# A change to a kernel

A Trainium2 kernel in raw Bass. Each change is traced through the code before it is run; then its result is given, and at the end why.

## The inputs

From the reference program:

~~~python
D_MODEL = 1024
BATCH = 1
SEQ = 1024
DEPTH = 1
DEC_BATCH = 8
DEC_SEQ = 8
PAST_LEN = 8192
PAGE_SIZE = 128
CONV_DIM = D_MODEL // 2
CONV_W = 3
GLA_HEADS = 4
GLA_DK = D_MODEL // 2
GLA_DV = D_MODEL
GLA_HEAD_K = GLA_DK // GLA_HEADS
GLA_HEAD_V = GLA_DV // GLA_HEADS
GLA_GATE_RANK = 16
GLA_GATE_TAU = 16.0
GLA_CHUNK = 16
PEER_HEADS = 8
PEER_NKEYS = 128
PEER_EXPERTS = PEER_NKEYS * PEER_NKEYS
PEER_QDIM = 256
PEER_HALF = PEER_QDIM // 2
PEER_TOPK = 16
PEER_BLOCK = 128
N_MOD = 6
EPS = 1e-6
IN_SIZES = (CONV_DIM, CONV_DIM, CONV_DIM, GLA_DK, GLA_DK, GLA_DV, GLA_DV, D_MODEL, D_MODEL, GLA_GATE_RANK)
W_IN_COLS = sum(IN_SIZES)
kernel_name = "hybrid_conv_gla_peer_decoder_step"
_drawn_inputs = setup_inputs
def setup_inputs(seed: int = 0) -> dict:
    key = jax.random.key(seed)
    ks = jax.random.split(key, 26)
    def nrm(k, shape, scale):
        return jax.random.normal(k, shape, jnp.float32) * scale
    def gain(k, width):
        return 1.0 + nrm(k, (DEPTH, width), 0.05)
    return {
        'x_prompt': nrm(ks[0], (BATCH, SEQ, D_MODEL), 1.0),
        'x_sample': nrm(ks[1], (DEC_BATCH, DEC_SEQ, D_MODEL), 1.0),
        'c_prompt': nrm(ks[2], (BATCH, D_MODEL), 1.0),
        'c_sample': nrm(ks[3], (DEC_BATCH, D_MODEL), 1.0),
        'state_conv': nrm(ks[4], (DEPTH, DEC_BATCH, CONV_W - 1, CONV_DIM), 1.0),
        'state_gla': nrm(ks[5], (DEPTH, DEC_BATCH, GLA_HEADS, GLA_HEAD_K, GLA_HEAD_V), 1.0),
        'norm_mix_pre': gain(ks[6], D_MODEL),
        'norm_mix_post': gain(ks[7], D_MODEL),
        'norm_ffn_pre': gain(ks[8], D_MODEL),
        'norm_ffn_post': gain(ks[9], D_MODEL),
        'w_ada': nrm(ks[10], (DEPTH, D_MODEL, N_MOD * D_MODEL), 0.5 * D_MODEL ** -0.5),
        'b_ada': nrm(ks[11], (DEPTH, N_MOD * D_MODEL), 0.02),
        'w_in': nrm(ks[12], (DEPTH, D_MODEL, W_IN_COLS), D_MODEL ** -0.5),
        'conv_w': nrm(ks[13], (DEPTH, CONV_W, CONV_DIM), CONV_W ** -0.5),
        'conv_b': nrm(ks[14], (DEPTH, CONV_DIM), 0.02),
        'w_alpha': nrm(ks[15], (DEPTH, GLA_GATE_RANK, GLA_DK), GLA_GATE_RANK ** -0.5),
        'b_alpha': nrm(ks[16], (DEPTH, GLA_DK), 0.1),
        'gla_norm_w': gain(ks[17], GLA_DV),
        'w_proj_a': nrm(ks[18], (DEPTH, CONV_DIM, D_MODEL), CONV_DIM ** -0.5),
        'w_proj_b': nrm(ks[19], (DEPTH, GLA_DV, D_MODEL), GLA_DV ** -0.5),
        'w_out': nrm(ks[20], (DEPTH, D_MODEL, D_MODEL), D_MODEL ** -0.5),
        'peer_wq': nrm(ks[21], (DEPTH, D_MODEL, PEER_HEADS * PEER_QDIM), D_MODEL ** -0.5),
        'peer_subkeys': nrm(ks[22], (DEPTH, PEER_HEADS, 2, PEER_NKEYS, PEER_HALF), PEER_HALF ** -0.5),
        'peer_u': nrm(ks[23], (DEPTH, PEER_EXPERTS, D_MODEL), D_MODEL ** -0.5),
        'peer_v': nrm(ks[24], (DEPTH, PEER_EXPERTS, D_MODEL), PEER_HEADS ** -0.5),
    }
def setup_inputs(seed=0):
    import zlib
    import numpy as np
    out = dict(_drawn_inputs(seed))
    spreads = {}
    factors = {'norm_ffn_post': 3.907, 'conv_b': 2.772}
    for name, (base, spread) in spreads.items():
        noise = np.random.default_rng([zlib.crc32(name.encode()), seed]).standard_normal(out[name].shape)
        drawn = base * np.exp(spread * noise) if base else spread * noise
        out[name] = __import__('jax').numpy.asarray(drawn.astype(out[name].dtype))
    for name, factor in factors.items():
        out[name] = (out[name] * factor).astype(out[name].dtype)
    return out
~~~

## The kernel

This version passes the check below. Parts that the changes do not touch are left out, as marked.

~~~python
import numpy as np
import concourse.bass as bass
from concourse import mybir
from concourse.alu_op_type import AluOpType as ALU
from contextlib import ExitStack
F32 = mybir.dt.float32
F32R = mybir.dt.float32r
BF16 = mybir.dt.bfloat16
U32 = mybir.dt.uint32
ACT = mybir.ActivationFunctionType
AX = mybir.AxisListType
P = 128
D = 1024
KD = D // P
SEQ = 1024
NSEQ, LSEQ = 8, 8
T = SEQ + NSEQ * LSEQ
# ... lines 18 to 24 left out
H, DK, DV = 4, 128, 256
RANK = 16
TAU = 16.0
LV = 7
PH, NK, TOPK = 8, 128, 16
HK = PH * TOPK
GR = 32
EPS = 1e-6
LOWEST = -3.0e38
ORDER = (0, 1, NT - 1) + tuple(range(2, NT - 1))
EARLY = 2 * P
LATE = EARLY + NSEQ * LSEQ
NROW = 4
GATE1, GAIN2, SHIFT2, GATE2 = range(NROW)
class Steps:
    def __init__(self, eng, sem, base=0):
        self.eng, self.sem, self.base, self.n = eng, sem, base, 0
# ... lines 42 to 47 left out
def rows(t):
# ... lines 49 to 53 left out
def chunk_masks():
    sums = np.zeros((2, LV + 2, P, P), np.float32)
    pairs = np.zeros((2, LV + 1, P, P), np.float32)
# ... lines 57 to 69 left out
        pairs[kind, LV] = ok & (i == j)
    return sums.transpose(2, 0, 1, 3).copy(), pairs.transpose(2, 0, 1, 3).copy()
class Scope:
    def __init__(self, nc, name):
        self.nc, self.name, self.tensors, self.engines, self.sems = nc, name, ExitStack(), ExitStack(), []
# ... lines 75 to 82 left out
    def sb(self, name, shape, dt=F32):
        return self.tensors.enter_context(self.nc.sbuf_tensor(f"{self.name}_{name}", shape, dt))
# ... lines 85 to 92 left out
    for bank, (t0, n) in zip(banks, TB):
# ... lines 94 to 110 left out
def norm_sums(nc, pe, s, ones, sq, banks, chunks=range(KD)):
    for k in chunks:
        pe.wait_ge(s["squared"], k + 1)
        for bank, (t0, n) in zip(banks, TB):
# ... lines 115 to 117 left out
def norm_roots(nc, act, s, banks, root, eps, width=D, base=0):
    for bank, (t0, n) in zip(banks, TB):
        nc.scalar.activation(root[:, t0:t0 + n], bank[:, 0:n], ACT.Ln, bias=eps[:, 0:1],
                             scale=1.0 / width).then_inc(s["logged"], 1)
    act.wait_ge(s["logged"], base + len(TB))
    nc.scalar.activation(root[:, :], root[:, :], ACT.Exp, scale=-0.5).then_inc(s["rooted"], 1)
def norm_sems(sc, tag=""):
    return {n: sc.sem(tag + n) for n in ("squared", "summed", "logged", "rooted")}
# ... lines 126 to 137 left out
def condition_phase(nc, A, G):
    with Scope(nc, "cond") as sc:
# ... lines 140 to 142 left out
        h_hi, h_lo = G["h_hi"], G["h_lo"]
# ... lines 144 to 152 left out
        root = sc.sb("root", [P, T])
        tmp = sc.sb("tmp", [P, T])
# ... lines 155 to 158 left out
        sig, silu, w_used, r_out, t_mm, mod_out, own, ready, done, high, low = (sc.sem(n) for n in (
# ... lines 160 to 166 left out
        def _(sp):
# ... lines 168 to 175 left out
            for q in range(NROW):
                sp.wait_ge(row_out, q + 1)
                sp.dma_start(A["rows"][q], lines[:, q, :]).then_inc(kept, 16)
            for k in range(KD):
                sp.wait_ge(done, k + 1)
                for part in PARTS:
                    sp.dma_start(A["h1"][part.index, :, k, 0:part.n], x[:, k, part.first:part.first + part.n]).then_inc(kept, 16)
            sp.wait_ge(kept, 16 * (NROW + KD * len(PARTS)))
        @block.gpsimd
        def _(pool):
            nc.gpsimd.memset(G["ones"][:, :], 1.0).then_inc(ready, 1)
            nc.gpsimd.memset(G["eps"][:, :], EPS).then_inc(ready, 1)
            nc.gpsimd.memset(G["one"][:, :], 1.0).then_inc(ready, 1)
            nc.gpsimd.memset(G["ident"][:, :], 0.0).then_inc(ready, 1)
# ... lines 190 to 196 stand in the diff
                nc.gpsimd.tensor_tensor(h_lo[:, k, :], x[:, k, :], h_hi[:, k, :].bitcast(F32), ALU.subtract)
        @block.scalar
        def _(act):
            act.wait_ge(small_in, 48)
            nc.scalar.activation(sc_c[:], c[:], ACT.Sigmoid).then_inc(sig, 1)
            for n in range(NL):
# ... lines 203 to 205 left out
                nc.scalar.activation(rows_mod[:, n % 2, :], PS[0:NC, n % 2, 0:WN], ACT.Copy).then_inc(r_out, 1)
# ... lines 207 to 212 left out
            for q in range(NROW):
                act.wait_ge(row_mm, q + 1)
                first = 2 * (q % 2)
                nc.scalar.activation(lines[:, q, :], PS[0:NC, first:first + 2, :].rearrange("c b d -> c (b d)"),
                                     ACT.Copy).then_inc(row_out, 1)
            for k in range(KD):
                act.wait_ge(done, k + 1)
                nc.scalar.activation(h_hi[:, k, :], x[:, k, :], ACT.Copy).then_inc(high, 1)
# ... lines 221 to 251 left out
                    last = nc.tensor.transpose(PS[0:NC, first + k // 4, k % 4 * P:(k % 4 + 1) * P], src[:, k, :], G["ident"][:, :])
# ... lines 253 to 276 left out
def heads_phase(nc, A, G):
    with Scope(nc, "gla") as sc:
# ... lines 279 to 281 left out
        h_hi, h_lo, PS = G["h_hi"], G["h_lo"], G["PS"]
# ... lines 283 to 285 left out
        low = sc.sb("low", [RANK + 1, NT * P])
# ... lines 287 to 307 left out
        sums, pairs = sc.sb("sums", [P, LV + 2, P], F32R), sc.sb("pairs", [P, LV + 1, P])
# ... lines 309 to 321 left out
        bank = lambda b: PS[:, b]
# ... lines 323 to 463 left out
                    nc.tensor.transpose(PS[:, 5, 0:DK], K[:, LV, :], G["ident"][:, :]).then_inc(M["t_mm"], 1)
# ... lines 465 to 499 left out
                        last = nc.tensor.matmul(PS[:, 3 + b, 0:n], G["ones"][:, :], src[:, t0:t0 + n],
                                                start=(e == 0), stop=(e == 1))
                last.then_inc(M["sums"], 1)
        @block.scalar
        def _(act):
# ... lines 505 to 509 left out
            with act.Fori(0, H) as i:
                for b, (t0, n) in enumerate(TB):
                    act.wait_ge(M["q_mm"], 3 * i + 1 + b)
                    nc.scalar.activation(q[:, t0:t0 + n], PS[:, b, 0:n], ACT.Copy,
                                         scale=float(DK) ** -0.5).then_inc(M["q_out"], 1)
# ... lines 515 to 523 left out
                    steps(nc.scalar.activation(part, part, ACT.Ln, bias=G["one"][0:n, 0:1]))
# ... lines 525 to 570 left out
        def _(dve):
# ... lines 572 to 579 left out
            with dve.Fori(0, H) as i:
# ... lines 581 to 646 left out
                for s in range(NSEQ):
                    dve.wait_ge(M["st_mm"], NST * i + NT + s)
                    nc.vector.scalar_tensor_tensor(out=Ss[:, s, :], in0=Ss[:, s, :],
                                                   scalar=Et[:, LV, (s + 1) * LSEQ - 1:(s + 1) * LSEQ],
                                                   in1=PS[:, 7 if s % 2 else 4, 0:DV], op0=ALU.mult,
                                                   op1=ALU.add).then_inc(M["st_out"], 1)
# ... lines 653 to 656 left out
                for e in range(2):
                    step(nc.vector.tensor_tensor(r[:, e, :], r[:, e, :], sg[:, e, :], ALU.mult))
                    nc.vector.scalar_tensor_tensor(out=o[:, e, :], in0=o[:, e, :], scalar=gnorm[:, bass.ds(2 * i + e, 1)],
                                                   in1=r[:, e, :], op0=ALU.mult, op1=ALU.mult).then_inc(M["normed"], 1)
# ... lines 661 to 664 left out
FRONT = 4
class Part:
    def __init__(self, index, first, last):
        self.index, self.tiles = index, range(first, last)
        self.rows = [rows(ORDER[u]) for u in self.tiles]
        self.at = [sum(self.rows[:i]) for i in range(len(self.rows))]
        self.n = sum(self.rows)
        self.samples = NT - 1 in ORDER[first:last]
        self.prompt = self.n - TAIL * self.samples
# ... lines 674 to 680 stand in the diff
        self.landed = [sc.sem(f"w_in{b}") for b in range(raws)]
        self.high, self.low, self.used = sc.sem("w_high"), sc.sem("w_low"), sc.sem("w_used")
    def bring(self, sp, i):
        if i < len(self.sources):
            if i >= self.raws:
                sp.wait_ge(self.low, i - self.raws + 1)
            src = self.sources[i]
            sp.dma_start(self.raw[:, i % self.raws, 0:src.shape[1]], src).then_inc(self.landed[i % self.raws], 16)
    def make_high(self, nc, act, i):
        if i < len(self.sources):
            nk = self.sources[i].shape[1]
            act.wait_ge(self.landed[i % self.raws], 16 * (i // self.raws) + 16)
            if i >= self.pairs:
                act.wait_ge(self.used, i - self.pairs + 1)
            nc.scalar.activation(self.hi[:, i % self.pairs, 0:nk], self.raw[:, i % self.raws, 0:nk], ACT.Copy).then_inc(self.high, 1)
    def make_low(self, nc, pool, i):
        if i < len(self.sources):
            nk = self.sources[i].shape[1]
            pool.wait_ge(self.high, i + 1)
            nc.gpsimd.tensor_tensor(self.lo[:, i % self.pairs, 0:nk], self.raw[:, i % self.raws, 0:nk],
                                    self.hi[:, i % self.pairs, 0:nk].bitcast(F32), ALU.subtract).then_inc(self.low, 1)
    def start(self, nc, sp=None, act=None, pool=None):
# ... lines 703 to 721 left out
class Halves:
    def __init__(self, sc, tag, chunks, n, source, group, slots=2):
        self.groups, self.group, self.slots, self.source = chunks // group, group, slots, source
        self.raw = sc.sb(f"{tag}_raw", [P, slots, group, n])
        self.hi, self.lo = sc.sb(f"{tag}_hi", [P, chunks, n], F32R), sc.sb(f"{tag}_lo", [P, chunks, n], F32R)
        self.landed = [sc.sem(f"{tag}_in{b}") for b in range(slots)]
        self.high, self.low = sc.sem(f"{tag}_high"), sc.sem(f"{tag}_low")
    def lows(self, k):
        return k // self.group + 1
    def fetch(self, sp, g):
        if g >= self.slots:
            sp.wait_ge(self.low, g - self.slots + 1)
        sp.dma_start(self.raw[:, g % self.slots], self.source(g)).then_inc(self.landed[g % self.slots], 16)
    def make_high(self, nc, act, g):
        here = slice(g * self.group, (g + 1) * self.group)
        act.wait_ge(self.landed[g % self.slots], 16 * (g // self.slots + 1))
        nc.scalar.activation(self.hi[:, here, :], self.raw[:, g % self.slots], ACT.Copy).then_inc(self.high, 1)
    def make_low(self, nc, dve, g):
        here = slice(g * self.group, (g + 1) * self.group)
        dve.wait_ge(self.high, g + 1)
# ... lines 742 to 748 stand in the diff
        self.idx, self.gate = sc.sb("idx", [P, NT, P], U32), sc.sb("gate", [P, NT, P])
        self.zw = sc.sb("zw", [P, self.NZ * BT, 2 * GR - 1])
        self.halves, self.pre = sc.sb("halves", [P, self.ND, 2, BT]), sc.sb("pre", [P, self.ND, BT])
        self.ge = sc.sb("ge", [P, self.ND, BT])
        self.hT = sc.sb("hT", [3 * GR, self.NH, D], BF16)
        self.sel, self.sel_in = sc.sb("sel", [3 * GR, GR], BF16), sc.sb("sel_in", [3 * GR, GR])
        self.y = sc.sb("y", [P, D])
        names = "sel_in ready idx_set h_spread dotted summed gelled weighed v_mm y_out y_saved".split()
        self.M = {n: sc.sem(n) for n in names}
        self.uv_in = [sc.sem(f"uv_in{b}") for b in range(self.NUV)]
        self.h_in = [sc.sem(f"h_in{b}") for b in range(self.NH)]
        self.tokens = []
        self.groups = []
        for u in range(NT):
            g = rows(ORDER[u]) // GR
            self.groups += [(u, j) for j in range(g)]
            self.tokens += [(u, c, j) for c in range(GR) for j in range(g)]
        self.before = [next(n for n, k in enumerate(self.tokens) if k[0] == u) for u in range(NT)] + [T]
        self.last_of = {g: max(n for n, k in enumerate(self.tokens) if (k[0], k[2]) == g) for g in self.groups}
        self.h_at = [max([self.before[u] - 24, 0] + ([self.last_of[self.groups[g - self.NH]] + 1] if g >= self.NH else []))
                     for g, (u, j) in enumerate(self.groups)]
        assert all(self.h_at[g] <= self.before[u] + j for g, (u, j) in enumerate(self.groups))
        assert self.h_at == sorted(self.h_at)
        self.at = {e: 0 for e in ("pool", "pe", "act", "dve", "sp")}
        self.loaded = 0
        self.ready_tiles = set()
# ... lines 775 to 777 left out
        self.at[engine] = max(first, upto)
        return range(first, upto)
    def fetch(self, pool, upto):
        for n in self.steps("pool", upto + self.AHEAD if upto else 0):
            u, c, j = self.tokens[n]
            if n == self.before[u]:
                pool.wait_ge(self.M["idx_set"], u + 1)
            if n >= self.NUV:
                pool.wait_ge(self.M["v_mm"], (n - self.NUV) // BT + 1)
            at = j * GR + c
            self.nc.gpsimd.indirect_dma_start(out=self.uv[:, n % self.NUV, :], out_offset=None, in_=self.A["uv"],
                                              in_offset=bass.IndirectOffsetOnAxis(ap=self.idx[:, u, at:at + 1], axis=0)
                                              ).then_inc(self.uv_in[n % self.NUV], 16)
# ... lines 791 to 824 left out
    def gelu(self, act, upto):
        nc, M = self.nc, self.M
        for n in self.steps("act", upto):
            u = self.tokens[n][0]
            if n % BT == BT - 1:
                q = n // BT
                act.wait_ge(M["summed"], q + 1)
                if q >= self.ND:
                    act.wait_ge(M["weighed"], q - self.ND + 1)
                nc.scalar.activation(self.ge[:, q % self.ND, :], self.pre[:, q % self.ND, :], ACT.Gelu_apprx_tanh).then_inc(M["gelled"], 1)
            if u and n == self.before[u] + 2:
                self.emptied(act, u - 1)
        if self.at["act"] == T and upto >= T:
            self.emptied(act, NT - 1)
# ... lines 839 to 844 left out
    def dots(self, dve, upto):
        nc, M, PS = self.nc, self.M, self.PS
        for n in self.steps("dve", upto):
            q, e = n // BT, n % BT
            s, d = n % self.NUV, (n // BT) % self.ND
            dve.wait_ge(self.uv_in[s], 16 * (n // self.NUV) + 16)
            if e == 0 and q >= self.ND:
                dve.wait_ge(M["gelled"], q - self.ND + 1)
            for f in range(2):
                dve.wait_ge(M["h_spread"], 2 * n + f + 1)
                part = self.uv[:, s, f * 512:(f + 1) * 512]
                nc.vector.tensor_tensor_reduce(part, part, PS[:, f, :], 1.0, 0.0, ALU.mult, ALU.add,
                                               self.halves[:, d, f, e:e + 1]).then_inc(M["dotted"], 1)
                if f == 0 and e == 0 and q:
                    self.weigh(dve, q - 1)
            if e == BT - 1:
                dve.wait_ge(M["dotted"], 2 * n + 2)
                nc.vector.tensor_tensor(self.pre[:, d, :], self.halves[:, d, 0, :], self.halves[:, d, 1, :],
                                        ALU.add).then_inc(M["summed"], 1)
        if self.at["dve"] == T and upto >= T:
            self.weigh(dve, T // BT - 1)
# ... lines 866 to 876 left out
    def turn(self, sp, upto):
        nc, M, A = self.nc, self.M, self.A
        for n in self.steps("sp", upto):
            u = self.tokens[n][0]
            while self.loaded < len(self.groups) and self.h_at[self.loaded] <= n:
                g = self.loaded
                t, j = self.groups[g]
                assert t in self.ready_tiles
                if g >= self.NH:
                    sp.wait_ge(M["h_spread"], 2 * self.last_of[self.groups[g - self.NH]] + 2)
                for piece in range(3):
                    sp.dma_start(self.hT[piece * GR:(piece + 1) * GR, g % self.NH, :],
                                 A["pieces"][t, piece, j * GR:(j + 1) * GR, :]).then_inc(self.h_in[g % self.NH], 16)
                self.loaded += 1
            if u and n == self.before[u] + 4:
                m = rows(ORDER[u - 1])
                sp.wait_ge(M["y_out"], u)
                sp.dma_start(A["y"][u - 1, 0:m, :], self.y[0:m, :]).then_inc(M["y_saved"], 16)
class Turns:
    def __init__(self, lo, hi, steps):
        self.lo, self.hi, self.steps = lo, hi, steps
    def before(self):
        return self.upto(-1)
# ... lines 900 to 902 left out
        a, b = self.upto(j - 1), self.upto(j)
        return (2 * a + (2 * (b - a) * k + nk - 1) // nk) / 2
def mix_phase(nc, A, G, part, gat, w, w0, a_in, lo, hi):
# ... lines 906 to 912 stand in the diff
        us = sc.sb("us", [P, NSEQ, CW - 1 + LSEQ]) if part.samples else None
        sig = sc.sb("sig", [P, 2, 2, n])
        taps, cbias = sc.sb("taps", [P, CW, CC]), sc.sb("cbias", [P, CC])
        past, last_s = sc.sb("past", [P, CC, NSEQ, CW - 1]), sc.sb("last_s", [P, CC, NSEQ, CW - 1])
        carry = G["carry"]
        small_in, a_out, v_out, own, tails, kept = (sc.sem(q) for q in "small_in a_out v_out own tails kept".split())
        s_saved = [sc.sem(f"s_saved{b}") for b in range(2)]
        block = sc.block()
        bank = lambda j: PS[:, FRONT + j % 4, 0:n]
        by_act = lambda j: j >= NCONV or j % 3 == 0
        acts = lambda j: sum(by_act(i) for i in range(j + 1))
        vecs = lambda j: sum(not by_act(i) for i in range(j + 1))
# ... lines 925 to 937 stand in the diff
                if j >= NCONV and (j - NCONV) % 2:
                    d = (j - NCONV) // 2
                    sp.wait_ge(a_out, acts(j))
                    sp.dma_start(A["sig"][part.index, d, :, :, 0:n], sig[:, d % 2]).then_inc(s_saved[d % 2], 16)
# ... lines 942 to 945 left out
            if part.index == len(BLOCKS) - 1:
                sp.wait_ge(tails, CC)
                sp.dma_start(A["out_conv_p"], carry[:]).then_inc(kept, 16)
                sp.wait_ge(kept, 16)
            for b in range(2):
# ... lines 951 to 959 stand in the diff
        @block.tensor
        def _(pe):
            gat.spread(pe, turns.before())
            for j in range(NJ):
                if j >= 4 and by_act(j - 4):
                    pe.wait_ge(a_out, acts(j - 4))
                elif j >= 4:
                    pe.wait_ge(v_out, vecs(j - 4))
# ... lines 968 to 978 stand in the diff
                    act.wait_ge(w.used, w0 + j + 1)
                    if j < NCONV:
                        if j:
                            act.wait_ge(v_out, vecs(j - 2))
                        nc.scalar.activation(cg[:, :], bank(j), ACT.Copy).then_inc(a_out, 1)
                    else:
# ... lines 985 to 997 stand in the diff
                gat.dots(dve, turns.upto(j))
                c = j // 3
                if j < NCONV and j % 3 == 1:
                    if part.index:
# ... lines 1002 to 1004 left out
                    dve.wait_ge(a_out, acts(j - 1))
# ... lines 1006 to 1027 left out
                if j < NCONV and j % 3 == 2:
                    dve.wait_ge(w.used, w0 + j + 1)
                    nc.vector.tensor_tensor(a_in[:, c, :], y[:, :], bank(j), ALU.mult).then_inc(v_out, 1)
                    dve.wait_ge(v_out, vecs(j))
class Resident:
    def __init__(self, sc, tag, chunks, n, raw):
        self.chunks, self.raw = chunks, raw
        self.hi, self.lo = sc.sb(f"{tag}_hi", [P, chunks, n], F32R), sc.sb(f"{tag}_lo", [P, chunks, n], F32R)
        self.high, self.low = sc.sem(f"{tag}_high"), sc.sem(f"{tag}_low")
    def lows(self, k):
        return 1
    def make_high(self, nc, act):
        nc.scalar.activation(self.hi[:], self.raw[:], ACT.Copy).then_inc(self.high, 1)
    def make_low(self, nc, dve):
        dve.wait_ge(self.high, 1)
        nc.vector.tensor_tensor(self.lo[:], self.raw[:], self.hi[:].bitcast(F32), ALU.subtract).then_inc(self.low, 1)
def merge_phase(nc, A, G, part, gat, w, w0, a_in, lo, hi):
# ... lines 1045 to 1054 stand in the diff
        block = sc.block()
        bank = lambda j: PS[:, FRONT + j % 4, 0:n]
        turns = Turns(lo, hi, NJ)
        @block.sync
# ... lines 1059 to 1078 stand in the diff
                sp.wait_ge(saved[b], 16 * KD // 2)
        @block.gpsimd
        def _(pool):
            gat.fetch(pool, turns.before())
            for j in range(NJ):
                gat.fetch(pool, turns.upto(j))
                w.make_low(nc, pool, w0 + j + w.pairs)
        @block.tensor
        def _(pe):
            gat.spread(pe, turns.before())
            for j in range(NJ):
                if j >= 4:
                    pe.wait_ge(part_out, j - 3)
# ... lines 1092 to 1122 stand in the diff
        nt, WC = len(part.tiles), 256
        x = Halves(sc, "x", KD, n, lambda g: A["merged"][part.index, :, 4 * g:4 * g + 4, 0:n], 4)
        m_out = sc.sem("m_out")
        block = sc.block()
        NQ = D // WC
        NJ = NQ * nt
        assert w0 % 2 == 0 and w.pairs % 2 == 0
        bank = lambda j: PS[0:part.rows[j % nt], FRONT + j % 4, 0:WC]
        turns = Turns(lo, hi, NJ)
# ... lines 1132 to 1150 left out
        def _(pe):
            gat.spread(pe, turns.before())
            for j in range(NJ):
                q, i = divmod(j, nt)
                tok = slice(part.at[i], part.at[i] + part.rows[i])
                if j >= 4:
                    pe.wait_ge(m_out, j - 3)
                pe.wait_ge(w.low, w0 + 2 * q + 2)
                at = (w0 + 2 * q) % w.pairs
                for k in range(KD):
                    pe.wait_ge(x.low, x.lows(k))
# ... lines 1162 to 1164 left out
                    last = nc.tensor.matmul(bank(j), x.lo[:, k, tok], w_hi, start=False, stop=(k == KD - 1))
                    if k == KD - 1:
                        last.then_inc(G["m_mm"], 1)
                        if i == nt - 1:
                            pe.wait_ge(G["m_mm"], part.m_before + j + 1)
                            pe.sem_inc(w.used, 2)
# ... lines 1171 to 1192 stand in the diff
    with Scope(nc, f"norm{part.index}") as sc:
        PS, nt = G["PS"], len(part.tiles)
        R = part.rows
        x = sc.sb("x", [P, nt, D])
# ... lines 1197 to 1203 stand in the diff
        gb_in, squared, logged, rooted, own, x2_done, h2_done = (sc.sem(q) for q in (
            "gb_in squared logged rooted own x2_done h2_done").split())
        x_in = [sc.sem(f"x_in{i}") for i in range(nt)]
        one, two, three, four, x2_saved, p_saved, t_mm, t_out, t_saved = (sc.sem(q) for q in (
            "one two three four x2_saved p_saved t_mm t_out t_saved").split())
# ... lines 1209 to 1211 left out
        rowsof = lambda i, q: (gs if sample[i] else gb)[0:R[i], q, :]
        second = lambda i: m_rows[0:R[i], i, :]
        turns = Turns(lo, hi, NJ)
        @block.sync
        def _(sp):
            for i, u in enumerate(part.tiles):
                sp.dma_start(x[0:R[i], i, :], A["x_rows"][u, 0:R[i], :]).then_inc(x_in[i], 16)
                if i == 0:
                    sp.dma_start(gb[:], A["rows"][0:3, 0:1, :].rearrange("q c d -> c q d").broadcast_to([P, 3, D])).then_inc(gb_in, 16)
# ... lines 1221 to 1270 left out
        def _(act):
            def roots(q, i):
                act.wait_ge(squared, q * nt + i + 1)
                nc.scalar.activation(root[0:R[i], q, i:i + 1], ss[0:R[i], q, i:i + 1], ACT.Ln, bias=G["eps"][0:R[i], 0:1],
                                     scale=1.0 / D).then_inc(logged, 1)
# ... lines 1276 to 1278 left out
            for j in range(NJ):
# ... lines 1280 to 1283 left out
                else:
                    act.wait_ge(h2_done, i + 1)
# ... lines 1286 to 1288 left out
                    nc.scalar.activation(first[0:R[i], :], x[0:R[i], i, :], ACT.Copy).then_inc(one, 1)
                    for e in range(2):
# ... lines 1291 to 1293 left out
                        nc.scalar.activation(hT[:, 4 * e:4 * e + 4, 0:R[i]],
                                             PS[:, FRONT + 2 * (i % 2) + e, :].rearrange("p (k t) -> p k t", k=4)[:, :, 0:R[i]],
                                             ACT.Copy).then_inc(t_out, 1)
                    act.wait_ge(two, i + 1)
                    nc.scalar.activation(third[0:R[i], :], second(i), ACT.Copy).then_inc(three, 1)
        @block.vector
        def _(dve):
            step = Steps(dve, own)
            if part.samples:
                step(nc.vector.memset(hT[:], 0.0), G["cleared"])
            gat.dots(dve, turns.before())
            for j in range(NJ):
                gat.dots(dve, turns.upto(j))
# ... lines 1307 to 1315 stand in the diff
                    dve.wait_ge(rooted, i + 1)
                    step(nc.vector.scalar_tensor_tensor(out=here, in0=here, scalar=root[0:m, 0, i:i + 1], in1=rowsof(i, GATE1),
                                                        op0=ALU.mult, op1=ALU.mult))
# ... lines 1319 to 1343 stand in the diff
        block = sc.block()
        N = 2 * PH
        NJ = N + 2
        whole = [i for i in range(nt) if R[i] == P]
        sides = 1 + part.samples
        turns = Turns(lo, hi, NJ)
        h = Turned(h_hi, h_lo, low, nt)
# ... lines 1351 to 1357 stand in the diff
                gat.turn(sp, turns.upto(j))
                if j < N:
                    w.bring(sp, w0 + j + w.pairs)
        @block.gpsimd
        def _(pool):
            gat.fetch(pool, turns.before())
# ... lines 1364 to 1368 left out
        def _(pe):
            gat.spread(pe, turns.before())
            for j in range(NJ):
# ... lines 1372 to 1377 left out
                if 1 <= j <= N:
# ... lines 1379 to 1384 left out
                    for t in range(nt):
                        last = nc.tensor.matmul(PS[0:R[t], FRONT + 2 + i % 2, t * NK:(t + 1) * NK],
                                                qT[:, i % 2, part.at[t]:part.at[t] + R[t]], sub[:, i, :], start=True, stop=True)
# ... lines 1388 to 1397 stand in the diff
                    act.wait_ge(w.used, w0 + j + 1)
                    if j >= 2:
                        act.wait_ge(s_mm, j - 1)
                    nc.scalar.activation(qT[:, j % 2, :], PS[:, FRONT + j % 2, 0:n], ACT.Copy).then_inc(q_out, 1)
                    w.make_high(nc, act, w0 + j + w.pairs)
                if 1 <= j <= N:
# ... lines 1404 to 1407 left out
                    full = PS[:, FRONT + 2 + i % 2, :].rearrange("p (t d) -> p t d", d=NK)
                    nc.scalar.activation(s1[:, i % 2, 0:len(whole), :], full[:, 0:len(whole), :], ACT.Copy).then_inc(s_out, 1)
                    if part.samples:
                        nc.scalar.activation(s1[0:TAIL, i % 2, nt - 1, :], full[0:TAIL, nt - 1, :], ACT.Copy).then_inc(s_out, 1)
# ... lines 1412 to 1428 stand in the diff
                    for t in range(nt):
                        last = nc.vector.max(best[0:R[t], t, i, 0:8], s1[0:R[t], i % 2, t, :])
                    step(last)
                    for t in range(nt):
                        nc.vector.max_index(place[0:R[t], t, i, 0:8], best[0:R[t], t, i, 0:8], s1[0:R[t], i % 2, t, :])
                        last = nc.vector.match_replace(s2[0:R[t], t, :], best[0:R[t], t, i, 0:8], s1[0:R[t], i % 2, t, :], LOWEST)
# ... lines 1435 to 1442 left out
class Turned:
    def __init__(self, hi, lo, low, tiles):
        self.hi, self.lo, self.low, self.tiles = hi, lo, low, tiles
    def lows(self, k):
        return self.tiles
def pick_phase(nc, A, G, part, gat, best, place, lo, hi):
    with Scope(nc, f"pick{part.index}") as sc:
        PS, nt = G["PS"], len(part.tiles)
        u0 = part.tiles[0]
        sums, sums2 = sc.sb("sums", [P, PH, TOPK * TOPK]), sc.sb("sums2", [P, PH, TOPK * TOPK])
        top, at = sc.sb("top", [P, PH, TOPK]), sc.sb("at", [P, PH, TOPK], U32)
# ... lines 1454 to 1465 left out
        turns = Turns(lo, hi, NJ - early)
# ... lines 1467 to 1486 left out
                        last = nc.tensor.transpose(PS[:, FRONT, e * P:(e + 1) * P], route[:, e, :], G["ident"][:, :])
# ... lines 1488 to 1562 left out
def last_phase(nc, A, G, gat):
    with Scope(nc, "fin") as sc:
# ... lines 1565 to 1567 left out
        ss, root = sc.sb("ss", [P, 2]), sc.sb("root", [P, 2])
        gain_in, squared, logged, rooted, scaled, done = (sc.sem(q) for q in "gain_in squared logged rooted scaled done".split())
        y_in, x2_in, saved = ([sc.sem(f"{q}{b}") for b in range(2)] for q in ("y_in", "x2_in", "saved"))
        block = sc.block()
        start = gat.at["dve"]
        at = [max(start + 24 + 16 * u, gat.before[u + 1] + 16) for u in range(NT - 1)]
# ... lines 1574 to 1577 left out
        R = [rows(t) for t in ORDER]
# ... lines 1579 to 1611 left out
        def _(act):
            def roots(u):
                m, b = R[u], u % 2
                act.wait_ge(squared, u + 1)
                nc.scalar.activation(root[0:m, b:b + 1], ss[0:m, b:b + 1], ACT.Ln, bias=G["eps"][0:m, 0:1],
                                     scale=1.0 / D).then_inc(logged, 1)
# ... lines 1618 to 1625 left out
        def _(dve):
# ... lines 1627 to 1638 left out
            def finish(u):
# ... lines 1640 to 1642 left out
                nc.vector.scalar_tensor_tensor(out=mine(u), in0=mine(u), scalar=root[0:m, b:b + 1],
                                               in1=(gain_s if u == sample else gain)[0:m, :], op0=ALU.mult, op1=ALU.mult).then_inc(scaled, 1)
                dve.wait_ge(scaled, u + 1)
                dve.wait_ge(x2_in[b], 16 * (u // 2) + 16)
                nc.vector.tensor_tensor(mine(u), mine(u), x2[0:m, b, :], ALU.add).then_inc(done, 1)
# ... lines 1648 to 1655 left out
def prepare_phase(nc, A, gat):
    with Scope(nc, "ready") as sc:
# ... lines 1658 to 1665 left out
        def _(act):
            act.wait_ge(gat.M["sel_in"], 16)
            nc.scalar.activation(gat.sel[:], gat.sel_in[:], ACT.Copy).then_inc(gat.M["ready"], 1)
SHARES = (94, 50, 38, 42, 90, 100)
# ... lines 1670 to 1676 stand in the diff
        with Scope(nc, "stream") as route:
            G["h_hi"], G["h_lo"] = route.sb("h_hi", [P, KD, T], F32R), route.sb("h_lo", [P, KD, T], F32R)
            condition_phase(nc, A, G)
            heads_phase(nc, A, G)
        with Scope(nc, "peer") as peer:
            gat = Gather(nc, A, G, peer)
            prepare_phase(nc, A, gat)
            with Scope(nc, "flow") as flow:
# ... lines 1685 to 1688 left out
                w0, lo, done = 0, 0, 0
                for part in PARTS:
# ... lines 1691 to 1701 left out
                    with Scope(nc, f"mid{part.index}") as mid:
                        m_rows = mid.sb("m", [P, len(part.tiles), D])
# ... lines 1704 to 1706 left out
                    with Scope(nc, f"lists{part.index}") as lists:
                        shape = [P, len(part.tiles), 2 * PH, TOPK]
# ... lines 1709 to 1720 left out
def arrange(i):
# ... lines 1722 to 1724 left out
    part = [i["w_in"][0][:, a:b] for a, b in zip(cuts[:-1], cuts[1:])]
    bg, cg, hin, q, k, v, r, ga, gb = (blocks_of(p) for p in part[:9])
    x = np.concatenate([i["x_prompt"].reshape(SEQ, D), i["x_sample"].reshape(NSEQ * LSEQ, D)]).T
    sums, pairs = chunk_masks()
# ... lines 1729 to 1763 left out
    arrays, A = {}, {}
    for name, a in arrange(inputs).items():
        arrays[f"in_{name}"] = a
        A[name] = nc.dram_tensor(f"in_{name}", a.shape, F32, kind="ExternalInput").ap()
    for name, shape in _OUTS.items():
        A[name] = nc.dram_tensor(name, shape, F32, kind="ExternalOutput").ap()
    for name, shape in _SCRATCH.items():
        A[name] = nc.dram_tensor(f"scratch_{name}", shape, BF16 if name == "pieces" else F32, kind="Internal").ap()
# ... lines 1772 to 1782 left out
~~~

## The check

Each version is built for the chip and then run in the instruction-level simulator with its race detector on. The run must end, and the outputs must be finite and agree with the reference within bounds. A version can fail by a data race, a semaphore race, a deadlock, NaN or inf, wrong values, a read of memory that it has not written, or a refusal by the build. The simulator fills memory that was never written with NaN and refuses most reads of bytes that still belong to an earlier tile.

## Change 1, to the kernel above

~~~diff
--- before.py
+++ after.py
@@ -190,7 +190,7 @@
             pool.wait_ge(ready, 4)
             nc.gpsimd.affine_select(out=G["ident"][:, :], in_=G["ident"][:, :], compare_op=ALU.not_equal,
                                     fill=1.0, base=0, pattern=[[-1, P]], channel_multiplier=1).then_inc(ready, 1)
-            nc.gpsimd.iota(G["iota"][:, :], [[1, P]], base=0, channel_multiplier=0,
+            nc.gpsimd.iota(G["iota"][:, :], [[1, TOPK]], base=0, channel_multiplier=0,
                            allow_small_or_imprecise_dtypes=True).then_inc(ready, 1)
             for k in range(KD):
                 pool.wait_ge(high, k + 1)
@@ -674,7 +674,7 @@
         self.first = col(ORDER[first])
 PARTS = [Part(i, a, b) for i, (a, b) in enumerate(BLOCKS)]
 class Stream:
-    def __init__(self, sc, sources, raws=2, pairs=4):
+    def __init__(self, sc, sources, raws=4, pairs=4):
         self.sources, self.raws, self.pairs = sources, raws, pairs
         self.raw = sc.sb("w", [P, raws, KD, P])
         self.hi, self.lo = sc.sb("w_hi", [P, pairs, KD, P], F32R), sc.sb("w_lo", [P, pairs, KD, P], F32R)
@@ -742,7 +742,7 @@
         nc.vector.tensor_tensor(self.lo[:, here, :], self.raw[:, g % self.slots], self.hi[:, here, :].bitcast(F32),
                                 ALU.subtract).then_inc(self.low, 1)
 class Gather:
-    NUV, NZ, ND, NH, AHEAD = 10, 3, 4, 6, 4
+    NUV, NZ, ND, NH, AHEAD = 10, 3, 4, 5, 4
     def __init__(self, nc, A, G, sc):
         self.nc, self.A, self.G, self.PS = nc, A, G, G["PS"]
         self.uv = sc.sb("uv", [P, self.NUV, 2 * D])
@@ -906,7 +906,7 @@
     with Scope(nc, f"mix{part.index}") as sc:
         n, NP = part.n, part.prompt
         PS = G["PS"]
-        h = Halves(sc, "h", KD, n, lambda g: A["h1"][part.index, :, 4 * g:4 * g + 4, 0:n], 4)
+        h = Halves(sc, "h", KD, n, lambda g: A["h1"][part.index, :, 2 * g:2 * g + 2, 0:n], 2)
         NJ, NCONV = 3 * CC + 2 * KD, 3 * CC
         cg, y = sc.sb("cg", [P, n]), sc.sb("y", [P, n])
         up = sc.sb("up", [P, CW - 1 + NP])
@@ -925,13 +925,15 @@
         turns = Turns(lo, hi, NJ)
         @block.sync
         def _(sp):
-            for g in range(h.groups):
+            for g in range(h.slots):
                 h.fetch(sp, g)
             for dst, src in ((taps, A["conv_w"]), (cbias, A["conv_b"]), (past, A["conv_state"])):
                 sp.dma_start(dst[:], src).then_inc(small_in, 16)
+            gat.turn(sp, turns.before())
+            for g in range(h.slots, h.groups):
+                h.fetch(sp, g)
             if w0 == 0:
                 w.start(nc, sp=sp)
-            gat.turn(sp, turns.before())
             for j in range(NJ):
                 gat.turn(sp, turns.upto(j))
                 w.bring(sp, w0 + j + w.pairs)
@@ -951,9 +953,9 @@
                 sp.wait_ge(s_saved[b], 16 * KD // 2)
         @block.gpsimd
         def _(pool):
+            gat.fetch(pool, turns.before())
             if w0 == 0:
                 w.start(nc, pool=pool)
-            gat.fetch(pool, turns.before())
             for j in range(NJ):
                 gat.fetch(pool, turns.upto(j))
                 w.make_low(nc, pool, w0 + j + w.pairs)
@@ -968,11 +970,11 @@
                 w.product(nc, pe, w0 + j, bank(j), h, lambda k, nk: gat.spread(pe, turns.within(j, k, nk)))
         @block.scalar
         def _(act):
+            gat.gelu(act, turns.before())
             for g in range(h.groups):
                 h.make_high(nc, act, g)
             if w0 == 0:
                 w.start(nc, act=act)
-            gat.gelu(act, turns.before())
             for j in range(NJ):
                 gat.gelu(act, turns.upto(j))
                 if by_act(j):
@@ -985,13 +987,13 @@
                         d, q = divmod(j - NCONV, 2)
                         if d >= 2 and q == 0:
                             act.wait_ge(s_saved[d % 2], 16 * (d // 2))
-                        nc.scalar.activation(sig[:, d % 2, q, :], bank(j), ACT.Sigmoid).then_inc(a_out, 1)
+                        nc.scalar.activation(sig[:, d % 2, q, :], bank(j), ACT.Tanh, scale=0.5).then_inc(a_out, 1)
                 w.make_high(nc, act, w0 + j + w.pairs)
         @block.vector
         def _(dve):
+            gat.dots(dve, turns.before())
             for g in range(h.groups):
                 h.make_low(nc, dve, g)
-            gat.dots(dve, turns.before())
             step = Steps(dve, own)
             dve.wait_ge(small_in, 48)
             for j in range(NJ):
@@ -1045,10 +1047,9 @@
     with Scope(nc, f"merge{part.index}") as sc:
         n, PS = part.n, G["PS"]
         a = Resident(sc, "a", CC, n, a_in)
-        o = Halves(sc, "o", KD, n, lambda g: A["ob"][part.index, :, g, :, 0:n], 2)
+        o = Halves(sc, "o", KD, n, lambda g: A["ob"][part.index, :, g // 2, g % 2:g % 2 + 1, 0:n], 1)
         NJ = 2 * KD
         sig = sc.sb("sig", [P, 2, 2, n])
-        merged = sc.sb("merged", [P, 2, n])
         part_out, done = sc.sem("part_out"), sc.sem("done")
         sig_in = [sc.sem(f"sig_in{b}") for b in range(2)]
         saved = [sc.sem(f"saved{b}") for b in range(2)]
@@ -1059,20 +1060,22 @@
         def _(sp):
             def gates(d):
                 if d >= 2:
-                    sp.wait_ge(done, d - 1)
+                    sp.wait_ge(saved[d % 2], 16 * (d // 2))
                 sp.dma_start(sig[:, d % 2], A["sig"][part.index, d, :, :, 0:n]).then_inc(sig_in[d % 2], 16)
-            for g in range(o.groups):
+            for g in range(o.slots):
                 o.fetch(sp, g)
             for d in range(2):
                 gates(d)
             gat.turn(sp, turns.before())
+            for g in range(o.slots, o.groups):
+                o.fetch(sp, g)
             for j in range(NJ):
                 d = j // 2
                 gat.turn(sp, turns.upto(j))
                 w.bring(sp, w0 + j + w.pairs)
                 if j % 2:
                     sp.wait_ge(done, d + 1)
-                    sp.dma_start(A["merged"][part.index, :, d, 0:n], merged[:, d % 2, :]).then_inc(saved[d % 2], 16)
+                    sp.dma_start(A["merged"][part.index, :, d, 0:n], sig[:, d % 2, 0, :]).then_inc(saved[d % 2], 16)
                     if d + 2 < KD:
                         gates(d + 2)
             for b in range(2):
@@ -1092,31 +1095,30 @@
                 w.product(nc, pe, w0 + j, bank(j), (a, o)[j % 2], lambda k, nk: gat.spread(pe, turns.within(j, k, nk)))
         @block.scalar
         def _(act):
+            gat.gelu(act, turns.before())
             a.make_high(nc, act)
             for g in range(o.groups):
                 o.make_high(nc, act, g)
-            gat.gelu(act, turns.before())
             for j in range(NJ):
                 gat.gelu(act, turns.upto(j))
                 w.make_high(nc, act, w0 + j + w.pairs)
         @block.vector
         def _(dve):
+            gat.dots(dve, turns.before())
             a.make_low(nc, dve)
             for g in range(o.groups):
                 o.make_low(nc, dve, g)
-            gat.dots(dve, turns.before())
             for j in range(NJ):
                 gat.dots(dve, turns.upto(j))
                 d, q = divmod(j, 2)
                 if q == 0:
                     dve.wait_ge(sig_in[d % 2], 16 * (d // 2) + 16)
                 dve.wait_ge(w.used, w0 + j + 1)
-                nc.vector.tensor_tensor(sig[:, d % 2, q, :], bank(j), sig[:, d % 2, q, :], ALU.mult).then_inc(part_out, 1)
+                nc.vector.scalar_tensor_tensor(out=sig[:, d % 2, q, :], in0=sig[:, d % 2, q, :], scalar=1.0, in1=bank(j), op0=ALU.add,
+                                               op1=ALU.mult).then_inc(part_out, 1)
                 if q:
                     dve.wait_ge(part_out, j + 1)
-                    if d >= 2:
-                        dve.wait_ge(saved[d % 2], 16 * (d // 2))
-                    nc.vector.tensor_tensor(merged[:, d % 2, :], sig[:, d % 2, 0, :], sig[:, d % 2, 1, :], ALU.add).then_inc(done, 1)
+                    nc.vector.tensor_tensor(sig[:, d % 2, 0, :], sig[:, d % 2, 0, :], sig[:, d % 2, 1, :], ALU.add).then_inc(done, 1)
 def out_phase(nc, A, G, part, gat, w, w0, m_rows, lo, hi):
     with Scope(nc, f"out{part.index}") as sc:
         n, PS = part.n, G["PS"]
@@ -1171,22 +1173,22 @@
                     gat.spread(pe, turns.within(j, k + 1, KD))
         @block.scalar
         def _(act):
+            gat.gelu(act, turns.before())
             for g in range(x.groups):
                 x.make_high(nc, act, g)
-            gat.gelu(act, turns.before())
             for j in range(NJ):
                 gat.gelu(act, turns.upto(j))
                 q, i = divmod(j, nt)
                 act.wait_ge(G["m_mm"], part.m_before + j + 1)
-                nc.scalar.activation(m_rows[0:part.rows[i], i, q * WC:(q + 1) * WC], bank(j), ACT.Copy).then_inc(m_out, 1)
+                nc.scalar.activation(m_rows[0:part.rows[i], i, q * WC:(q + 1) * WC], bank(j), ACT.Copy, scale=0.5).then_inc(m_out, 1)
                 if i == nt - 1:
                     for e in range(2):
                         w.make_high(nc, act, w0 + 2 * q + e + w.pairs)
         @block.vector
         def _(dve):
+            gat.dots(dve, turns.before())
             for g in range(x.groups):
                 x.make_low(nc, dve, g)
-            gat.dots(dve, turns.before())
             for j in range(NJ):
                 gat.dots(dve, turns.upto(j))
 def norm_phase(nc, A, G, part, gat, m_rows, lo, hi):
@@ -1197,7 +1199,7 @@
         gb = sc.sb("gb", [P, 3, D])
         assert not part.samples or part.index == 0
         gs = gat.uv[0:TAIL, 0:2, :].rearrange("p s d -> p (s d)")[:, 0:3 * D].rearrange("p (q d) -> p q d", q=3)
-        tmp = sc.sb("tmp", [P, 2, D])
+        tmp = sc.sb("tmp", [P, D])
         ss, root = sc.sb("ss", [P, 2, nt]), sc.sb("root", [P, 2, nt])
         first, third, fourth = (sc.sb(q, [P, D], BF16) for q in ("first", "third", "fourth"))
         hT = sc.sb("hT", [P, KD, P])
@@ -1307,9 +1309,9 @@
                 stage, i = divmod(j, nt)
                 m, here = R[i], m_rows[0:R[i], i, :]
                 if stage == 0:
-                    if i >= 2:
-                        dve.wait_ge(squared, i - 1)
-                    nc.vector.tensor_tensor_reduce(tmp[0:m, i % 2, :], here, here, 1.0, 0.0, ALU.mult, ALU.add,
+                    if i:
+                        dve.wait_ge(squared, i)
+                    nc.vector.tensor_tensor_reduce(tmp[0:m, :], here, here, 1.0, 0.0, ALU.mult, ALU.add,
                                                    ss[0:m, 0, i:i + 1]).then_inc(squared, 1)
                 if stage == 1:
                     dve.wait_ge(gb_in, 16 + 16 * NSEQ * part.samples)
@@ -1319,25 +1321,23 @@
                     dve.wait_ge(x_in[i], 16)
                     nc.vector.tensor_tensor(here, here, x[0:m, i, :], ALU.add).then_inc(x2_done, 1)
                     dve.wait_ge(x2_done, i + 1)
-                    dve.wait_ge(squared, nt + max(i - 1, 0))
-                    nc.vector.tensor_tensor_reduce(tmp[0:m, i % 2, :], here, here, 1.0, 0.0, ALU.mult, ALU.add,
+                    dve.wait_ge(squared, nt + i)
+                    nc.vector.tensor_tensor_reduce(tmp[0:m, :], here, here, 1.0, 0.0, ALU.mult, ALU.add,
                                                    ss[0:m, 1, i:i + 1]).then_inc(squared, 1)
                 if stage == 2:
                     dve.wait_ge(rooted, nt + i + 1)
-                    if i == 0:
-                        dve.wait_ge(squared, 2 * nt)
-                    step(nc.vector.scalar_tensor_tensor(out=tmp[0:m, i % 2, :], in0=here, scalar=root[0:m, 1, i:i + 1],
+                    step(nc.vector.scalar_tensor_tensor(out=x[0:m, i, :], in0=here, scalar=root[0:m, 1, i:i + 1],
                                                         in1=rowsof(i, GAIN2), op0=ALU.mult, op1=ALU.mult))
-                    nc.vector.tensor_tensor(x[0:m, i, :], tmp[0:m, i % 2, :], rowsof(i, SHIFT2), ALU.add).then_inc(h2_done, 1)
+                    nc.vector.tensor_tensor(x[0:m, i, :], x[0:m, i, :], rowsof(i, SHIFT2), ALU.add).then_inc(h2_done, 1)
 def keys_phase(nc, A, G, part, gat, w, w0, best, place, lo, hi):
     with Scope(nc, f"keys{part.index}") as sc:
         n, PS = part.n, G["PS"]
         R, nt = part.rows, len(part.tiles)
-        raw = sc.sb("raw", [P, nt, KD, P])
+        raw = sc.sb("raw", [P, 2, KD, P])
         h_hi, h_lo = sc.sb("h_hi", [P, KD, n], F32R), sc.sb("h_lo", [P, KD, n], F32R)
         sub = sc.sb("sub", [P, 2 * PH, NK])
         qT = sc.sb("qT", [P, 2, n])
-        s1, s2 = sc.sb("s1", [P, 2, nt, NK]), sc.sb("s2", [P, nt, NK])
+        s1, s2 = sc.sb("s1", [P, 2, nt, NK]), raw[:, 1, 0:nt, :]
         h_in = [sc.sem(f"h_in{i}") for i in range(nt)]
         high, low = sc.sem("high"), sc.sem("low")
         sub_in, q_out, s_mm, s_out, own, listed = (sc.sem(q) for q in "sub_in q_out s_mm s_out own listed".split())
@@ -1351,7 +1351,9 @@
         @block.sync
         def _(sp):
             for i, u in enumerate(part.tiles):
-                sp.dma_start(raw[:, i], A["h2"][u]).then_inc(h_in[i], 16)
+                if i >= 2:
+                    sp.wait_ge(low, i - 1)
+                sp.dma_start(raw[:, i % 2], A["h2"][u]).then_inc(h_in[i], 16)
             sp.dma_start(sub[:], A["subkeys"]).then_inc(sub_in, 16)
             gat.turn(sp, turns.before())
             for j in range(NJ):
@@ -1388,10 +1390,10 @@
                     last.then_inc(s_mm, 1)
         @block.scalar
         def _(act):
+            gat.gelu(act, turns.before())
             for i in range(nt):
                 act.wait_ge(h_in[i], 16)
-                nc.scalar.activation(h_hi[:, :, part.at[i]:part.at[i] + R[i]], raw[:, i, :, 0:R[i]], ACT.Copy).then_inc(high, 1)
-            gat.gelu(act, turns.before())
+                nc.scalar.activation(h_hi[:, :, part.at[i]:part.at[i] + R[i]], raw[:, i % 2, :, 0:R[i]], ACT.Copy).then_inc(high, 1)
             for j in range(NJ):
                 gat.gelu(act, turns.upto(j))
                 if j < N:
@@ -1412,17 +1414,19 @@
         @block.vector
         def _(dve):
             step = Steps(dve, own)
+            gat.dots(dve, turns.before())
             if part.samples:
                 step(nc.vector.memset(best[:, nt - 1], 0.0))
                 step(nc.vector.memset(place[:, nt - 1], 0))
             for i in range(nt):
                 here = slice(part.at[i], part.at[i] + R[i])
                 dve.wait_ge(high, i + 1)
-                nc.vector.tensor_tensor(h_lo[:, :, here], raw[:, i, :, 0:R[i]], h_hi[:, :, here].bitcast(F32),
+                nc.vector.tensor_tensor(h_lo[:, :, here], raw[:, i % 2, :, 0:R[i]], h_hi[:, :, here].bitcast(F32),
                                         ALU.subtract).then_inc(low, 1)
-            gat.dots(dve, turns.before())
             for j in range(NJ):
                 gat.dots(dve, turns.upto(j))
+                if j == 2:
+                    dve.wait_ge(low, nt)
                 if 2 <= j:
                     i = j - 2
                     dve.wait_ge(s_out, sides * (i + 1))
@@ -1670,7 +1674,7 @@
 def hybrid_decoder(nc, A):
     with Scope(nc, "all") as top:
         G = {"PS": top.ps("PS", [P, 8, 512])}
-        for name, shape in (("ones", [P, P]), ("ident", [P, P]), ("iota", [P, NK]), ("eps", [P, 1]), ("one", [P, 1]),
+        for name, shape in (("ones", [P, P]), ("ident", [P, P]), ("iota", [P, TOPK]), ("eps", [P, 1]), ("one", [P, 1]),
                             ("carry", [P, CC, CW - 1])):
             G[name] = top.sb(name, shape)
         G["m_mm"], G["cleared"] = top.sem("m_mm"), top.sem("cleared")
~~~

### Trace

Step 1. Hunks in order.
- The iota pattern and `G["iota"]` shrink from 128 to 16 columns.
- `Stream` raws 2 to 4: `raw`, `landed`, waits on `low`.
- `Gather.NH` 6 to 5: `hT`, `h_in`, `h_at`.
- mix: `h` in groups of 2 chunks, two fetches then `gat.turn`, then the other fetches. Gather preludes move forward on Pool, ACT and DVE. Sigmoid becomes Tanh of half the input.
- merge: `o` in groups of 1; `merged` is removed and `sig[:, d%2, 0]` stored instead; `gates` waits on `saved`; the multiply becomes `(sig+1)*bank`; a DVE wait is removed.
- out: preludes move; the PSUM copy takes scale 0.5.
- norm: `tmp` has one slot; stage 2 goes through `x`.
- keys: `raw` has two slots; `s2` is a view of slot 1; new waits on `low`; preludes move.

Step 2. Iota. Writer and tile agree: pattern `[[1, TOPK]]` gives 16 columns into `[P, TOPK]`. The readers are not among the printed lines. The printed selection tables are TOPK wide (`top`, `at`, `best`, `place`), which suits a 16-wide ramp, but no printed line proves it.

Step 3. Stream. Can a raw slot be overwritten early? `bring(4)` waits `low >= 1`, and low 1 follows high 1, so both readers of slot 0 have finished. `bring(7)` waits low 4 and takes slot 3. `make_high(4)` waits `landed[0] >= 32`. Each landed semaphore has one DMA outstanding. The inside of `start` is left out; with raws equal to pairs, items 0 to 3 meet no wait in `bring`.

Step 4. NH = 5: do the two assertions hold? Tiles have 4, 4, 2, 4, ... groups, starting at tokens 0, 128, 256, 320, 448.
- g4: 104. g5 reuses g0, whose last token is 124: max(104, 125) = 125, limit 129. g6 126, g7 127.
- g8: 232. g9 reuses g4 (last 252): 253, limit 257.
- g10 to g12: 296. g13 reuses g8 (last 318): 319, limit 323.
- g14: 424. g15 to g17: 445, 446, 447, limits 449 to 451. g18: 552.

The list is sorted, and the full tiles repeat the last pattern. Both assertions hold.

Step 5. Does SP now wait on a token too recent? At n = 125 it waits `h_spread >= 250`, which is token 124. That token needs only groups already loaded. PE spreads tokens below `upto(j)` inside product j, whose weights were brought no later than iteration j-4, so nothing SP does after that turn is needed first. The wait is met.

Step 6. mix prelude. SP fetches groups 0 and 1, runs its turn, then fetch(2) waits low 1. DVE does dots before `make_low`, ACT does gelu before `make_high`, PE spreads first. The gather work of all five engines therefore precedes every wait on `low`, and SP supplies `hT` before fetch(2). Slices `2*g:2*g+2` for g = 0..3 cover eight chunks, and `lows(k)` is k//2+1. In part 0, `w.start` on SP follows the fetches; ACT and Pool reach theirs afterwards. No cycle.

Step 7. merge, source and slots. `o` has 8 groups; g = 7 reads `ob` at head 3, half 7%2 = 1, shape [P,1,n], equal to `raw[:, 1]`. fetch(7) waits low 6, so slot 1 (group 5) is free. SP runs its turn before fetch(2), as in mix.

Step 8. merge, arithmetic and reuse. tanh(x/2)+1 is 2·sigmoid(x), so the merged rows are doubled. The out product is linear, and `scale=0.5` on its evacuation restores them before the norm's eps matters. The stt has one PSUM input, which VectorE permits; the PSUM page of the Trainium skill warns only against two.

Is `sig` overwritten while being stored? d = 0: the add follows part_out 2, done 1, store, then `gates(2)` waits `saved[0] >= 16`. d = 7: `gates(7)` waits `saved[1] >= 48`, stores 1, 3 and 5. done also covers the DVE read of half 1. The removed DVE wait protected `merged`; its role passes to `sig_in`, which cannot rise before the store has landed.

Step 9. norm. Stage 0 trip i waits `squared >= i`; stage 1 trip i waits nt+i: exactly the previous writer of the sole `tmp`. Stage 2 writes `x[0:m, i]`, whose last printed reader was the add counted by `x2_done`, awaited in stage 1. The stt goes through `step` before the in-place add; the body of `Steps` is left out, but the former tmp-to-add dependence needed the same completion. The removed `squared >= 2*nt` guarded `tmp`, which stage 2 no longer touches. ACT reads `x` after `h2_done`.

Step 10. keys, memory. Tile 2 enters slot 0 after low 1, when ACT and DVE have read tile 0. `s2 = raw[:, 1, 0:nt, :]` is [P, nt, 128], which fits in the 8 chunks. Its first write, at j = 2, follows `low >= nt`; tile 1's DMA, ACT read and DVE read are all before that. Rows R[t] are written by `match_replace` before use.

Step 11. keys, order. Here SP waits `low` before `gat.turn(before)`, while DVE does dots before its lows. Can the dots need a group that this turn would load? The body of `upto` and `BLOCKS` are left out. Four 128-wide tiles fill a score bank, so nt is at most 4; EARLY/LATE point to 3 tiles a part. With SHARES as fractions (sum 414, 224 before keys), part 1 enters near token 184 and part 2 near 528. A prelude would be a few tokens, or none if `upto(-1)` is `lo`. Loads fall at 125–127, 232, 253 and 445–447, 552; y stores at 132, 452, 580. None falls in those windows, so the dots run on groups already in `hT`. Part 0 has no tokens ready. The cycle stays open on these figures, though it is the thinnest margin.

Step 12. Space, n near 384. Stream adds 8 KiB; NH and iota give back about 2.4. mix gives 6 KiB, merge 6, norm 4, keys 5.5. out keeps its size, about 36 KiB of its own against norm's 38 beside the same `m_rows`. The total cannot be formed, but the large phases shrink or stay near level.

Step 13. Nothing found fails. The riskiest new access is `gates(d+2)` refilling `sig` over a store, closed by `sp.wait_ge(saved[d % 2], 16 * (d // 2))`. The remaining doubts are the keys order and the unseen iota readers. The forecast is a pass.

Verdict before the run: it passes the check (chance of passing: 82 in 100).

### Result

The version passed the check. It also gave the right result on a Trainium2 chip.

## Why change 1 passed

A near version was refused by the build:

~~~text
AssertionError: ran out of SBUF while allocating tensor mix1_sig (dt.float32[128, 2, 2, 384]); need 6144B, have 5912B (base=223432, top=229344)
  line 1772, in kernel: hybrid_decoder(nc, A)
  line 1700, in hybrid_decoder: mix_phase(nc, A, G, part, gat, w, w0, a_in, marks[0], marks[1])
  line 914, in mix_phase: sig = sc.sb("sig", [P, 2, 2, n])
  line 84, in sb: return self.tensors.enter_context(self.nc.sbuf_tensor(f"{self.name}_{name}", shape, dt))
~~~

From that version to this one:

~~~diff
--- before.py
+++ after.py
@@ -907,5 +907,5 @@
         n, NP = part.n, part.prompt
         PS = G["PS"]
-        h = Halves(sc, "h", KD, n, lambda g: A["h1"][part.index, :, 4 * g:4 * g + 4, 0:n], 4)
+        h = Halves(sc, "h", KD, n, lambda g: A["h1"][part.index, :, 2 * g:2 * g + 2, 0:n], 2)
         NJ, NCONV = 3 * CC + 2 * KD, 3 * CC
         cg, y = sc.sb("cg", [P, n]), sc.sb("y", [P, n])
@@ -926,11 +926,13 @@
         @block.sync
         def _(sp):
-            for g in range(h.groups):
+            for g in range(h.slots):
                 h.fetch(sp, g)
             for dst, src in ((taps, A["conv_w"]), (cbias, A["conv_b"]), (past, A["conv_state"])):
                 sp.dma_start(dst[:], src).then_inc(small_in, 16)
+            gat.turn(sp, turns.before())
+            for g in range(h.slots, h.groups):
+                h.fetch(sp, g)
             if w0 == 0:
                 w.start(nc, sp=sp)
-            gat.turn(sp, turns.before())
             for j in range(NJ):
                 gat.turn(sp, turns.upto(j))
@@ -1336,5 +1338,5 @@
         sub = sc.sb("sub", [P, 2 * PH, NK])
         qT = sc.sb("qT", [P, 2, n])
-        s1, s2 = sc.sb("s1", [P, 2, nt, NK]), sc.sb("s2", [P, nt, NK])
+        s1, s2 = sc.sb("s1", [P, 2, nt, NK]), raw[:, 1, 0:nt, :]
         h_in = [sc.sem(f"h_in{i}") for i in range(nt)]
         high, low = sc.sem("high"), sc.sem("low")
@@ -1424,4 +1426,6 @@
             for j in range(NJ):
                 gat.dots(dve, turns.upto(j))
+                if j == 2:
+                    dve.wait_ge(low, nt)
                 if 2 <= j:
                     i = j - 2
~~~

The place that the message names is SBUF in mix. `raws=4` adds 2·8·128·4 = 8192 B to the live `Stream`. `NH` 5 returns 2048 B and the shorter `G["iota"]` 448 B, net +5696 B. The near version, still with four-chunk `h` groups, was refused at `mix1_sig`: 6144 B needed, 5912 B left, 232 B short, as the message states.

This version's `A["h1"][part.index, :, 2 * g:2 * g + 2, 0:n], 2)` cuts the two `raw` slots by 2·2·384·4 = 6144 B. `sig` then ends at about the old base 223432, with about 5900 B left for `taps`, `cbias`, `past` and `last_s`, about 576 B if `CC` is 4. Mix with n = 384 ends 448 B below its end in the kernel before the change. Rule, from the message: live tensors must end by 229344.

Smaller groups are the reason for the other SP edit. With four groups and two slots, `fetch(2)` waits on `low`, while DVE does its prelude dots before `make_low`. `gat.turn(sp, turns.before())` now stands between the first two fetches and the rest, so dots needing an `hT` load are not held behind that wait. The old order with two-chunk groups was not run. The keys view `s2 = raw[:, 1, 0:nt, :]` likewise saves 1536 B for three tiles, guarded by `dve.wait_ge(low, nt)`.

The trace in hindsight. Steps 6 and 12 decided it: 6 closes the prelude order, and 12 counts the mix saving, but without seeing that mix with four-chunk groups is refused, 232 B short at `sig`.

Step 11's lists are incomplete. `n == self.before[u] + 4` also gives y stores at 260 and 324, and the loads at 104, 296, 319 and 424 from step 4 are left out; none is near 184 or 528, so its conclusion is unchanged.

Step 12 rests on a guess, "the large phases shrink or stay near level": at n = 384 mix and merge fall 448 B, keys rises 64, norm 1600, out 5696. Step 11's token figures rest on left-out marks; the message confirms n = 384 for part 1. Step 2's iota readers and step 9's `Steps` body are also unseen. The pass settles these in the simulator and the right result on the chip.

To carry over. When a change deepens a buffer that stays live across phases, recount each phase's net SBUF; where smaller groups pay for it, check that fetches now waiting on slot release do not precede work the releasing engine needs first.
